# A change to a kernel

A Trainium2 kernel in Tile. Each change is traced through the code before it is run; then its result is given, and at the end why.

## The inputs

From the reference program:

~~~python
D_MODEL = 1024
BATCH = 1
SEQ = 1024
DEPTH = 1
DEC_BATCH = 8
DEC_SEQ = 8
PAST_LEN = 8192
PAGE_SIZE = 128
SSD_EXPAND = 2
SSD_WIDTH = SSD_EXPAND * D_MODEL
SSD_HEAD_DIM = 64
SSD_HEADS = SSD_WIDTH // SSD_HEAD_DIM
SSD_GROUPS = 8
SSD_HEADS_PER_GROUP = SSD_HEADS // SSD_GROUPS
SSD_STATE = 128
SSD_CONV = 4
SSD_CHUNK = 128
SSD_CONV_DIM = SSD_WIDTH + 2 * SSD_GROUPS * SSD_STATE
S5_WIDTH = D_MODEL
S5_GROUP_SIZE = 16
S5_GROUPS = S5_WIDTH // S5_GROUP_SIZE
S5_STATE = 64
DT_MIN = 0.001
DT_MAX = 0.1
NORM_EPS = 1e-6
PROJ_SIZES = (SSD_WIDTH, SSD_CONV_DIM, SSD_HEADS, S5_WIDTH, S5_WIDTH, D_MODEL, D_MODEL)
PROJ_DIM = sum(PROJ_SIZES)
kernel_name = 'hybrid_ssd_s5_gated_decode_step'
_first_inputs = setup_inputs
_narrow_inputs = setup_inputs
~~~

## The kernel

This version passes the check below. Parts that the changes do not touch are left out, as marked.

~~~python
import math
from contextlib import ExitStack
import numpy as np
import concourse.bacc as bacc
import concourse.bass as bass
import concourse.tile as tile
from concourse import mybir
from concourse.bass_utils import run_bass_kernel_spmd
F32 = mybir.dt.float32
F32R = mybir.dt.float32r
I32 = mybir.dt.int32
AF = mybir.ActivationFunctionType
ALU = mybir.AluOpType
MUL, ADD, SUB, MAX, MIN = ALU.mult, ALU.add, ALU.subtract, ALU.max, ALU.min
P = 128
TOK = 1088
BLOCKS = ((0, 512), (512, 288), (800, 288))
HALF, QTR = 544, 272
LAG = 4
RATE_S5, RATE_SSD = 1.45, 1.5
WARM = 14
EPS = 1e-6
NOSYNC = mybir.DependencyInfo(mybir.DependencyClass.NoSync, mybir.DependencyReason.DATA)
NEG = -1e30
W_GLU, W_DS5, W_DSSD, W_OUT = 80, 88, 96, 112
C_ID, C_TRI, C_NEG, C_STRI, C_SNEG, C_SBLK, C_SB8, C_EYE, C_ONE, C_R4 = 0, 128, 256, 384, 448, 512, 576, 584, 600, 728
NCONST = 732
K_NW, K_CW, K_CB, K_SNW, K_BG, K_DS, K_D5, K_DTB, K_AL, K_FW = 0, 8, 136, 168, 184, 192, 208, 216, 248, 280
NPACK = 288
class Ordered:
    def __init__(self, tc, engine):
        self.tc, self.engine, self.last = tc, engine, None
    def __getattr__(self, name):
        f = getattr(self.engine, name)
        def call(*args, **kw):
            ins = f(*args, **kw).ins
            if self.last is not None:
                self.tc.add_manual_dep(ins, self.last.name, NOSYNC, reason="order")
            self.last = ins
        return call
class Kernel:
    def __init__(self, ctx, tc, a):
        self.ctx, self.tc, self.a, self.nc = ctx, tc, a, tc.nc
        self.n = 0
        self.pe = Ordered(tc, tc.nc.tensor)
        self.sync0 = Ordered(tc, tc.nc.sync)
        self.side = []
        self.credit = 0.0
    def pool(self, name, side=None, **kw):
        p = self.tc.tile_pool(name=name, bufs=1, side=side, reuse_waits="tile", **kw)
        return p
    def name(self, s):
        self.n += 1
        return f"{s}_{self.n}"
    def t(self, pool, shape, tag, bufs=1, dt=F32):
        return pool.tile(shape, dt, tag=tag, bufs=bufs, name=self.name(tag))
    def mm(self, *args, **kw):
        self.pe.matmul(*args, **kw)
    def tr(self, *args):
        self.pe.transpose(*args)
    def psum(self, tag):
        bufs = {"d": 3, "t": 2, "y": 2, "s": 1}[tag]
        return self.pp.tile([P, 512], F32, tag=tag, bufs=bufs, name=self.name("ps" + tag))
    def rsqrt_steps(self, pool, v, shape, tag, V):
        y = self.t(pool, shape, tag + "y")
        w = self.t(pool, shape, tag + "w")
        V.tensor_scalar(y.bitcast(I32), v.bitcast(I32), 1, None, op0=ALU.logical_shift_right)
        yield y
        V.tensor_scalar(y.bitcast(I32), y.bitcast(I32), -1, 0x5F3759DF, op0=MUL, op1=ADD)
        yield y
        V.tensor_scalar(v, v, -0.5, None, op0=MUL)
        yield y
        for _ in range(3):
            V.tensor_tensor(w, v, y, op=MUL)
            yield y
            V.tensor_tensor(w, w, y, op=MUL)
            yield y
            V.scalar_tensor_tensor(y, w, 1.5, y, op0=ADD, op1=MUL)
            yield y
    def rsqrt(self, pool, v, shape, tag, V=None):
        for y in self.rsqrt_steps(pool, v, shape, tag, V or self.nc.vector):
            pass
        return y
    def weights(self, idx, sync=None, S=None, V=None, width=P):
        nc = self.nc
        raw = self.t(self.wp, [P, 8, width], "raw", 2)
        hi = self.t(self.wp, [P, 8, width], "whi", 2, F32R)
        lo = self.t(self.wp, [P, 8, width], "wlo", 2, F32R)
        (sync or nc.sync).dma_start(raw, self.a["wt"][idx] if idx is not None else self.a["wdt"])
        if S is None:
            self.split((hi, lo, raw), nc.scalar, nc.vector)
        return hi, lo, raw
    @staticmethod
    def split(w, S, V):
        hi, lo, raw = w
        S.copy(hi, raw)
        V.tensor_tensor(lo, raw, hi.bitcast(F32), op=SUB)
    def dense(self, idx, xh, xl, evac, width=P, blocks=BLOCKS, w=None):
        wh, wl, _ = w or self.weights(idx, width=width)
        n = 8
        for bi, (b0, nb) in enumerate(blocks):
            ps = self.psum("d")
            for k in range(n):
                for j, (l, m) in enumerate(((wh, xh), (wl, xh), (wh, xl))):
                    self.mm(ps[:width, :nb], l[:, k % 8], m[k][:, b0:b0 + nb],
                            start=k == 0 and j == 0, stop=k == n - 1 and j == 2)
            evac(bi, b0, nb, ps[:width, :nb])
            yield
    def drive(self, main, rate=0.0):
        for _ in main:
            self.credit += rate
            while self.credit >= 1:
                self.credit -= 1
                self.stage()
    def stage(self):
        while self.side:
            try:
                next(self.side[0])
                return True
            except StopIteration:
                self.side.pop(0)
        return False
    def flush(self):
        while self.stage():
            pass
        self.credit = 0.0
    def cmul(self, E, tmp, shape, ore, oim, ar, ai, br, bi, tag="cm"):
        for o, x, y, op in ((ore, br, bi, SUB), (oim, bi, br, ADD)):
            t1 = self.t(tmp, shape, tag + "1")
            t2 = self.t(tmp, shape, tag + "2")
            E.tensor_tensor(t1, ar, x, op=MUL)
            E.tensor_tensor(t2, ai, y, op=MUL)
            E.tensor_tensor(o, t1, t2, op=op)
    def setup(self):
        nc, ctx = self.nc, self.ctx
        self.cp = ctx.enter_context(self.pool("const", side="left"))
        self.wp = ctx.enter_context(self.pool("weights", side="left"))
        self.sg = ctx.enter_context(self.pool("stage", side="left"))
        self.pp = ctx.enter_context(self.pool("psum", space=bass.MemoryType.PSUM))
        self.dp = ctx.enter_context(self.tc.tile_pool(name="dram", bufs=1, space=bass.MemoryType.DRAM))
        self.cn = self.t(self.cp, [P, NCONST], "cn")
        self.pk = self.t(self.cp, [P, NPACK], "pk")
        cn = self.cn
        self.ident = cn[:, C_ID:C_ID + P]
        self.tri = cn[:, C_TRI:C_TRI + P]
        self.neg = cn[:, C_NEG:C_NEG + P]
        self.ones = cn[:, C_ONE:C_ONE + P]
        self.d = {}
        for nm, sh in (("cs", [32, TOK]), ("yz", [16, P, TOK]), ("ssq", [8, TOK]), ("rs", [8, TOK]),
                       ("sz5", [8, P, TOK]), ("ta", [8, P, TOK]), ("tb", [8, P, TOK]), ("mb", [8, P, TOK])):
            self.d[nm] = [self.dp.tile(sh[1:], F32, tag=f"{nm}{i}", name=f"d_{nm}{i}") for i in range(sh[0])] \
                if len(sh) == 3 else self.dp.tile(sh, F32, tag=nm, name=f"d_{nm}")
    def zt(self):
        return self.t(self.sg, [P, 512], "zt", 3)
    def norm_in(self, tiles, dst):
        nc, a, pk = self.nc, self.a, self.pk
        V, S, G = Ordered(self.tc, nc.vector), Ordered(self.tc, nc.scalar), Ordered(self.tc, nc.gpsimd)
        self.hh = [self.t(self.hp, [P, TOK], f"hh{k}", dt=F32R) for k in range(8)]
        self.hl = [self.t(self.hp, [P, TOK], f"hl{k}", dt=F32R) for k in range(8)]
        with ExitStack() as st:
            p0 = st.enter_context(self.pool("p0", side="left"))
            sync = self.sync0
            wu = self.t(p0, [P, P], "wu")
            G.memset(wu, 0.0)
            on = self.t(p0, [P, 32], "on")
            G.memset(on, 1.0)
            acc = self.psum("s")
            for _ in range(WARM):
                self.mm(acc[:, :P], wu, wu, start=True, stop=True)
            xr = {}
            def load(h, k):
                x = xr[h, k] = self.t(p0, [P, HALF], "x", 16)
                sync.dma_start(x, a["xt"][:, k, HALF * h:HALF * h + HALF])
            def weight(idx):
                raw = self.t(self.wp, [P, 8, P], "raw", 2)
                sync.dma_start(raw, a["wt"][idx])
                return self.t(self.wp, [P, 8, P], "whi", 2, F32R), self.t(self.wp, [P, 8, P], "wlo", 2, F32R), raw
            sync.dma_start(pk, a["pk"])
            ws = [weight(tiles[0])]
            load(0, 0)
            load(0, 1)
            ws.append(weight(tiles[1]))
            for k in range(2, 8):
                load(0, k)
            sync.dma_start(self.cn, a["cn"])
            for k in range(8):
                load(1, k)
            nw = lambda k: pk[:, K_NW + k:K_NW + k + 1]
            sl = lambda h: slice(HALF * h, HALF * h + HALF)
            sq = {}
            def split(k, h, E=V):
                x, hi, lo = xr[h, k], self.hh[k][:, sl(h)], self.hl[k][:, sl(h)]
                S.activation(hi, x, AF.Copy, scale=nw(k))
                E.scalar_tensor_tensor(lo, x, nw(k), hi.bitcast(F32), op0=MUL, op1=SUB)
            def square(k, h, E):
                t = sq[h, k] = self.t(p0, [P, HALF], "sq", 8)
                if E is S:
                    S.activation(t, xr[h, k], AF.Square)
                else:
                    E.tensor_tensor(t, xr[h, k], xr[h, k], op=MUL)
            W = HALF // 4
            def add(k, h):
                for j in range(4):
                    self.mm(acc[32 * j:32 * j + 32, :W], on, sq[h, k][:, W * j:W * j + W], start=k == 0, stop=k == 7)
            bank = {}
            def product(j, h, k):
                wh, wl, _ = ws[j]
                for b in range(2):
                    if k == 0:
                        bank[j, h, b] = self.psum("tdyddtydtdyddtyd"[4 * h + 2 * (j % 2) + b])
                    c = slice(HALF * h + QTR * b, HALF * h + QTR * b + QTR)
                    for i, (l, m) in enumerate(((wh, self.hh), (wl, self.hh), (wh, self.hl))):
                        self.mm(bank[j, h, b][:, :QTR], l[:, k], m[k][:, c], start=k + i == 0, stop=k == 7 and i == 2)
            rsb = self.t(p0, [P, TOK], "rsb")
            half = {}
            def norms(h):
                v = self.t(p0, [P, W], "v", 2)
                V.tensor_scalar(v, acc[:, :W], 1.0 / 1024, EPS, op0=MUL, op1=ADD)
                yield
                for rs in self.rsqrt_steps(p0, v, [P, W], "r", V):
                    yield
                ex = half[h] = self.t(p0, [P, 4, W], "ex", 2)
                V.tensor_tensor(ex, rs.unsqueeze(1).to_broadcast([P, 4, W]),
                                self.cn[:, C_R4:C_R4 + 4].unsqueeze(2).to_broadcast([P, 4, W]), op=MUL)
            def spread(h):
                for b in range(2):
                    ps = self.psum("y")
                    self.mm(ps[:, :QTR], self.ones, half[h][:, 2 * b:2 * b + 2].rearrange("p j w -> p (j w)"), start=True, stop=True)
                    S.copy(rsb[:, HALF * h + QTR * b:HALF * h + QTR * b + QTR], ps[:, :QTR])
            def gates(h):
                todo = []
                for j in range(2):
                    for b in range(2):
                        c = slice(HALF * h + QTR * b, HALF * h + QTR * b + QTR)
                        z, th = self.t(p0, [P, QTR], "z", 4), self.t(p0, [P, QTR], "th", 4)
                        V.tensor_tensor(z, bank[j, h, b][:, :QTR], rsb[:, c], op=MUL)
                        S.activation(th, z, AF.Tanh, scale=0.5)
                        todo.append((j, c, z, th))
                        yield
                for j, c, z, th in todo:
                    V.scalar_tensor_tensor(z, th, 1.0, z, op0=ADD, op1=MUL)
                    sync.dma_start(dst[j][:, c], z)
                    yield
            def scale(k, h):
                (G if k % 2 else V).tensor_tensor(xr[h, k], xr[h, k], rsb[:, sl(h)], op=MUL)
            def finish(h):
                scale(0, h)
                for k in range(8):
                    if k < 7:
                        scale(k + 1, h)
                        yield
                    split(k, h)
                    yield
            def weight_split(j, k0, k1):
                wh, wl, raw = (x[:, k0:k1] for x in ws[j])
                S.copy(wh, raw)
                V.tensor_tensor(wl, raw, wh.bitcast(F32), op=SUB)
            def mix(*gens, n=(1, 1)):
                gens = list(gens)
                while any(gens):
                    for i, g in enumerate(gens):
                        for _ in range(n[i]):
                            if g and next(g, 1):
                                gens[i] = None
                                break
            def some(g, n):
                for _ in range(n):
                    next(g, None)
            weight_split(0, 0, 2)
            split(0, 0)
            weight_split(0, 2, 8)
            split(1, 0)
            weight_split(1, 0, 8)
            for k in range(2, 8):
                split(k, 0)
            for k in range(8):
                square(k, 0, S if k in (3, 5, 7) else G)
            for k in range(5):
                split(k, 1)
            for j, k in ((0, 0), (0, 1), (1, 0), (1, 1)):
                product(j, 0, k)
            for k in range(2, 8):
                product(0, 0, k)
                product(1, 0, k)
                if k > 3:
                    add(k - 4, 0)
            for k in range(4, 8):
                add(k, 0)
            nA = norms(0)
            some(nA, 3)
            for k in range(5, 8):
                some(nA, 2)
                split(k, 1)
            some(nA, 99)
            for k in range(8):
                square(k, 1, S if k in (3, 5, 7) else G)
            for k in range(6):
                product(0, 1, k)
            spread(0)
            for k in range(6, 8):
                product(0, 1, k)
            gA = gates(0)
            some(gA, 8)
            for k in range(8):
                add(k, 1)
            nB, fA = norms(1), finish(0)
            ws.append(weight(tiles[2]))
            weight_split(2, 0, 8)
            mix(nB, fA)
            for k in range(6):
                product(1, 1, k)
            spread(1)
            for k in range(6, 8):
                product(1, 1, k)
            ws.append(weight(tiles[3]))
            some(fA, 4)
            gB = gates(1)
            some(gB, 8)
            weight_split(3, 0, 8)
            some(fA, 99)
            for _ in finish(1):
                pass
        for h in range(2):
            for k in range(8 + LAG):
                for j, kk in ((2, k), (3, k - LAG)):
                    if 0 <= kk < 8:
                        product(j, h, kk)
                        if kk == 7:
                            for b in range(2):
                                self.silu_evac(dst[j], HALF * h + QTR * b, bank[j, h, b][:, :QTR])
                if h == 1 and k % 2:
                    yield
    def decays(self, p):
        nc, pk, cn = self.nc, self.pk, self.cn
        V, S = nc.vector, nc.scalar
        cp = self.cp
        W = 288
        keep = lambda nm, w=W: self.t(cp, [P, w], nm)
        self.dt, self.ncs, self.dec = keep("dt"), keep("ncs"), keep("dec")
        self.etot, self.etots = keep("etot", 256), keep("etots", 256)
        if True:
            dts = self.t(p, [32, 1115], "xc", 8)
            b1, b2 = (self.t(p, [P, TOK], "ysb", 2) for _ in range(2))
            yield from self.dense(None, self.hh, self.hl,
                                  lambda bi, b0, nb, ps: S.copy(dts[:, b0:b0 + nb], ps), width=32)
            yield
            ps = self.psum("t")
            for c in range(9):
                n = P if c < 8 else 64
                self.tr(ps[:n, c * 32:(c + 1) * 32], dts[:, c * P:c * P + n], self.ident[:32, :32])
            dt = self.dt
# ... lines 352 to 409 left out
    def conv_tile(self, p, idx, mt, out):
        nc = self.nc
        V, S, G = nc.vector, nc.scalar, nc.gpsimd
# ... lines 413 to 416 left out
        def evac(bi, b0, nb, ps):
            if bi < 2:
                S.copy(xp[:, 3 + b0:3 + b0 + nb], ps)
            else:
# ... lines 421 to 424 left out
                xc = self.t(p, [P, 1115], "xc", 8)
                cw = lambda j: self.cwh[:, mt * 4 + j:mt * 4 + j + 1]
                W = 1112
                S.activation(xc[:, :W], xp[:, 3:], AF.Identity, bias=self.cwh[:, 128 + mt:129 + mt], scale=cw(3))
                for j in (2, 1, 0):
                    V.scalar_tensor_tensor(xc[:, :W], xp[:, j:j + W], cw(j), xc[:, :W], op0=MUL, op1=ADD)
                S.activation(xp[:, :W], xc[:, :W], AF.Tanh)
                V.scalar_tensor_tensor(xc[:, :W], xp[:, :W], 1.0, xc[:, :W], op0=ADD, op1=MUL)
                out.append(xc)
        yield from self.dense(idx, self.hh, self.hl, evac)
    def gate_tile(self, p, idx, out):
        nc = self.nc
        sz = self.t(p, [P, TOK], "sz", 3)
        out.append(sz)
        def evac(bi, b0, nb, ps):
            th = self.zt()
            nc.scalar.activation(th[:, :nb], ps, AF.Tanh, scale=0.5)
            nc.vector.scalar_tensor_tensor(sz[:, b0:b0 + nb], th[:, :nb], 1.0, ps, op0=ADD, op1=MUL)
        yield from self.dense(idx, self.hh, self.hl, evac)
    def silu_evac(self, dst, b0, ps):
        nc, nb = self.nc, ps.shape[1]
        th = self.zt()
        nc.scalar.activation(th[:, :nb], ps, AF.Tanh, scale=0.5)
        nc.vector.scalar_tensor_tensor(th[:, :nb], th[:, :nb], 1.0, ps, op0=ADD, op1=MUL)
        nc.sync.dma_start(dst[:, b0:b0 + nb], th[:, :nb])
    def silu_out(self, idx, dst):
        yield from self.dense(idx, self.hh, self.hl, lambda bi, b0, nb, ps: self.silu_evac(dst, b0, ps))
    def tanh_out(self, idx, dst):
        nc = self.nc
        def evac(bi, b0, nb, ps):
            th = self.zt()
            nc.scalar.activation(th[:, :nb], ps, AF.Tanh, scale=0.5)
            nc.sync.dma_start(dst[:, b0:b0 + nb], th[:, :nb])
        yield from self.dense(idx, self.hh, self.hl, evac)
    def ssd(self, p, g, xcs, szs):
        nc, a = self.nc, self.a
        V, S, G = nc.vector, nc.scalar, nc.gpsimd
        x0, x1, Bc, Cc = xcs
        ys = [self.t(p, [P, TOK], "ysb", 2) for _ in range(2)]
        h4 = lambda x: x.rearrange("p (h q) -> p h q", h=4)
        s0 = self.t(p, [P, 8, 256], "s0")
        nc.sync.dma_start(s0, a["s0"][g])
        state = [None]
        chunk = {}
        def prepare(c):
            smp = c == 8
            L = 64 if smp else P
# ... lines 472 to 543 left out
        def round_(r):
            L, hc, cl, xs, ea, m, bt, xdt, xd, bx = chunk[8]
            for tag, b in (("s", 4 * r), ("t", 4 * r + 2)):
                sp = self.psum(tag)
                for j in range(2):
                    self.mm(sp[:, 256 * j:256 * j + 256], bx[:, b + j], xd[:64], start=True, stop=True)
                sv = s0[:, b:b + 2].rearrange("p b q -> p (b q)")
                V.tensor_tensor(sv, sv, sp, op=ADD)
# ... lines 552 to 567 left out
        ps = self.psum("s")
# ... lines 569 to 576 left out
    def s5_params(self, p, px):
        nc, a = self.nc, self.a
        V, S, G = nc.vector, nc.scalar, nc.gpsimd
# ... lines 580 to 612 left out
        step, _ = exp(x, 32, "ex1", False)
# ... lines 614 to 625 left out
        def reduce(x):
            n = tm("rn", 32)
            V.tensor_scalar(n, x, 1.0 / two_pi, 12582912.0, op0=MUL, op1=ADD)
            V.tensor_scalar(n, n, 12582912.0, None, op0=SUB)
            for c in (c1, c2, c3):
                V.scalar_tensor_tensor(x, n, -c, x, op0=MUL, op1=ADD)
# ... lines 632 to 636 left out
        V.tensor_scalar(h, ang, 0.5, None, op0=MUL)
        V.tensor_tensor(h2, h, h, op=MUL)
# ... lines 639 to 641 left out
        V.scalar_tensor_tensor(sn, sn, 1.0, h, op0=ADD, op1=MUL)
# ... lines 643 to 647 left out
        V.scalar_tensor_tensor(sin, cs, 1.0, sn, op0=ADD, op1=MUL)
        V.tensor_scalar(sin, sin, 2.0, None, op0=MUL)
        V.scalar_tensor_tensor(cm1, sn, -2.0, sn, op0=MUL, op1=MUL)
        V.tensor_scalar(cos, cm1, 1.0, None, op0=ADD)
        yield
        a_re, a_im = tm("a_re"), tm("a_im")
        V.tensor_tensor(a_re, mag, cos, op=MUL)
        V.tensor_tensor(a_im, mag, sin, op=MUL)
# ... lines 656 to 659 left out
        V.tensor_tensor(den, lr, lr, op=MUL)
        V.tensor_tensor(t2, li, li, op=MUL)
        V.tensor_tensor(den, den, t2, op=ADD)
# ... lines 663 to 680 left out
        for lo, n in ((1, 1), (2, 2), (4, 3)):
# ... lines 682 to 701 left out
        for lo, hi, n, o in ((1, 1, 1, 2), (1, 2, 1, 3), (2, 2, 1, 4), (1, 4, 3, 5)):
# ... lines 703 to 705 left out
    def u_tile(self, p, i):
        nc = self.nc
        S = nc.scalar
        ub = self.t(p, [P, 8, 136], "ub", 1)
        def evac(bi, b0, nb, ps):
            npr = min(nb, 1024 - b0)
            S.copy(ub[:, :, 8 + b0 // 8:8 + (b0 + npr) // 8], ps[:, :npr].rearrange("p (c j) -> p j c", j=8))
            if npr < nb:
                S.copy(ub[:, :, 0:8], ps[:, npr:].rearrange("p (c j) -> p j c", j=8))
                nc.sync.dma_start(self.ud[i].rearrange("(j k) g c -> (k g) j c", j=8), ub)
        yield from self.dense(48 + i, self.hh, self.hl, evac)
    def s5(self, p):
        nc, a = self.nc, self.a
        V, S, G = nc.vector, nc.scalar, nc.gpsimd
        B = [dict() for _ in range(9)]
        def kernels(i):
# ... lines 722 to 724 left out
            gd = self.dp.tile([P, 240], F32, tag=f"gd{i}", name=f"d_gd{i}")
# ... lines 726 to 728 left out
            CA = self.t(p, [P, 2, 4, 9, 16], "CA", 2)
# ... lines 730 to 766 left out
        def inputs(i):
            b = B[i]
            ps4 = slice(4 * i, 4 * i + 4)
            U = b["U"] = self.t(p, [P, 8, 136], "U")
# ... lines 771 to 830 left out
        def run(g, n):
            for _ in range(n):
                next(g)
                yield
# ... lines 835 to 855 left out
    def gelu_tile(self, p, i):
        nc = self.nc
        V, S = nc.vector, nc.scalar
        yl = self.t(p, [P, 8, 136], "yl", 2)
        nc.sync.dma_start(yl, self.yd[i].rearrange("(i k) g c -> (k g) i c", i=8))
        yg = self.t(p, [P, TOK], "yg", 1)
        S.activation(yg[:, :1024].rearrange("p (c j) -> p j c", j=8), yl[:, :, 8:], AF.Gelu_apprx_tanh)
        S.activation(yg[:, 1024:].rearrange("p (c j) -> p j c", j=8), yl[:, :, :8], AF.Gelu_apprx_tanh)
        S.copy(self.yh[i], yg)
        V.tensor_tensor(self.yl[i], yg, self.yh[i].bitcast(F32), op=SUB)
    def glu(self, p, gh, gl):
        nc, pk = self.nc, self.pk
        V, S, G = nc.vector, nc.scalar, nc.gpsimd
        bh = self.t(p, [P, 8], "bh")
        V.tensor_scalar(bh, pk[:, K_BG:K_BG + 8], 0.5, None, op0=MUL)
        for m in range(8):
# ... lines 872 to 875 left out
            G.tensor_tensor(sz, sz, y, op=MUL)
            def evac(bi, b0, nb, ps):
                sl = slice(b0, b0 + nb)
                t = self.zt()[:, :nb]
                S.activation(t, ps, AF.Tanh, scale=0.5, bias=bh[:, m:m + 1])
                V.scalar_tensor_tensor(t, t, 1.0, sz[:, sl], op0=ADD, op1=MUL)
                S.activation(gh[m][:, sl], t, AF.Copy, scale=0.25)
                V.scalar_tensor_tensor(gl[m][:, sl], t, 0.25, gh[m][:, sl].bitcast(F32), op0=MUL, op1=SUB)
            yield from self.dense(W_GLU + m, self.yh, self.yl, evac)
    def down_s5(self, gh, gl):
        nc = self.nc
        for m in range(8):
            def evac(bi, b0, nb, ps):
                sl = slice(b0, b0 + nb)
                tb = self.zt()[:, :nb]
                nc.sync.dma_start(tb, self.d["tb"][m][:, sl])
                nc.vector.scalar_tensor_tensor(tb, tb, 1.0, ps, op0=ADD, op1=MUL)
                nc.sync.dma_start(self.d["mb"][m][:, sl], tb)
            yield from self.dense(W_DS5 + m, gh, gl, evac)
    def group_norms(self, p):
        nc = self.nc
        V = nc.vector
        v = self.t(p, [P, 68], "gv")
        flat = lambda d: d.rearrange("g t -> (g t)").rearrange("(p c) -> p c", c=68)
        nc.sync.dma_start(v, flat(self.d["ssq"]))
        V.tensor_scalar(v, v, 1.0 / 256, EPS, op0=MUL, op1=ADD)
        r = self.rsqrt(p, v, [P, 68], "gn")
        nc.sync.dma_start(flat(self.d["rs"]), r)
    def yn_block(self, p, t0, hs, ls):
        nc = self.nc
        V, S = nc.vector, nc.scalar
# ... lines 907 to 919 left out
    def down_ssd(self, p, t0, yn, mh, ml):
        nc = self.nc
        V, S = nc.vector, nc.scalar
# ... lines 923 to 941 left out
    def out_proj(self, p, t0, mh, ml, last):
        nc, a = self.nc, self.a
        V, S, G = nc.vector, nc.scalar, nc.gpsimd
# ... lines 945 to 947 left out
        acc = [None, None]
        W = QTR // 4
        todo = []
        def add(q, m, sq):
            if m == 0:
                acc[q] = self.psum("y")
            for j in range(4):
                self.mm(acc[q][32 * j:32 * j + 32, :W], self.ones[:, :32], sq[:, W * j:W * j + W], start=m == 0, stop=m == 7)
        def finish(q):
            v = self.t(p, [P, W], "fv", 2)
            V.tensor_scalar(v, acc[q][:, :W], 1.0 / 1024, EPS, op0=MUL, op1=ADD)
            rs = self.rsqrt(p, v, [P, W], "fr")
            ex = self.t(p, [P, 4, W], "fx")
            V.tensor_tensor(ex, rs.unsqueeze(1).to_broadcast([P, 4, W]),
                            self.cn[:, C_R4:C_R4 + 4].unsqueeze(2).to_broadcast([P, 4, W]), op=MUL)
            yield
            rp = self.psum("t")
            self.mm(rp[:, :QTR], self.ones, ex.rearrange("p j w -> p (j w)"), start=True, stop=True)
            rc = self.zt()
            S.copy(rc[:, :QTR], rp[:, :QTR])
            for i in (5, 0, 1, 2, 6, 3, 4, 7):
                fw, o = self.pk[:, K_FW + i:K_FW + i + 1], xo[q][:, i]
                if i < 5:
                    V.scalar_tensor_tensor(o, o, fw, rp[:, :QTR], op0=MUL, op1=MUL)
                else:
                    G.tensor_scalar(o, o, fw, 1.0, op0=MUL, op1=MUL)
                    G.tensor_tensor(o, o, rc[:, :QTR], op=MUL)
                nc.sync.dma_start(a["y"][:, i, t0 + QTR * q:t0 + QTR * q + QTR], o)
        ws = {}
# ... lines 977 to 979 left out
        for m, q in order:
            if m not in ws:
                ws[m] = self.weights(W_OUT + m)
            def evac(_, b0, nb, ps):
                o = xo[q][:, m]
                V.tensor_tensor(o, o, ps, op=ADD)
                sq = self.zt()
                S.activation(sq[:, :nb], o, AF.Square)
                if todo:
                    add(*todo.pop())
                todo.append((q, m, sq))
# ... lines 991 to 997 left out
        def end():
            add(*todo.pop())
            for q in (1,) if last else (0, 1):
                f = finish(q)
                next(f)
                yield
                for _ in f:
                    pass
        self.ending = end()
    def build(self):
# ... lines 1008 to 1011 left out
        self.ud = [self.dp.tile([P, 8, 136], F32, tag=f"ud{i}", name=f"d_ud{i}") for i in range(8)]
        self.yd = [self.dp.tile([P, 8, 136], F32, tag=f"yd{i}", name=f"d_yd{i}") for i in range(8)]
        p = left.enter_context(self.pool("s5", side="left"))
        start = self.norm_in([56, 57, 58, 59], self.d["sz5"])
        next(start)
        with ExitStack() as sx:
            self.side = [self.s5_params(p, sx.enter_context(self.pool("s5x", side="left")))]
            self.drive(start, 2.0)
            self.flush()
        py = left.enter_context(self.pool("s5y", side="left"))
        for i in range(8):
            if i == 1:
                self.side = [self.s5(py)]
            self.drive(self.u_tile(py, i), RATE_S5)
        for m in range(4, 8):
            self.drive(self.silu_out(56 + m, self.d["sz5"][m]), RATE_S5)
        for m in range(8):
            self.drive(self.tanh_out(64 + m, self.d["ta"][m]), RATE_S5)
        self.flush()
        left.close()
        self.cst = self.t(self.cp, [P, 32, 8, 3], "cst")
        nc.sync.dma_start(self.cst, a["cst"])
        self.cwh = self.t(self.cp, [P, 160], "cwh")
        nc.vector.tensor_scalar(self.cwh, self.pk[:, K_CW:K_CW + 160], 0.5, None, op0=MUL)
        p = left.enter_context(self.pool("ssd", side="left"))
        self.cso = self.t(p, [P, 32, 9, 3], "cso")
        dec = self.decays(p)
        for _ in range(3):
            next(dec)
        self.side = [dec]
        for g in range(8):
            xcs, szs = [], []
            for j in range(4):
                self.drive(self.conv_tile(p, 6 * g + j, (2 * g, 2 * g + 1, 16 + g, 24 + g)[j], xcs), RATE_SSD)
            for j in range(2):
                self.drive(self.gate_tile(p, 6 * g + 4 + j, szs), RATE_SSD)
# ... lines 1048 to 1100 left out
    same = j[:, None] // 8 == j[None, :] // 8
# ... lines 1102 to 1110 left out
_PERM = (np.arange(8)[:, None, None] * 128 + np.arange(8)[None, None, :] * 16 + np.arange(16)[None, :, None]).reshape(-1)
def _tiles(w):
    K, M = w.shape
    return w.reshape(K // P, P, M // P, P).transpose(2, 1, 0, 3)
def _pairs(v):
    r = v.reshape((32, 2) + v.shape[1:])
    return np.ascontiguousarray(r.transpose((1, 2, 0) + tuple(range(3, r.ndim))).reshape((P, 32) + v.shape[2:]))
# ... lines 1118 to 1131 left out
    wt = np.ascontiguousarray(np.concatenate([wi, glu, ds5, dss, _tiles(f(w_out)[0])]))
    wdt = np.ascontiguousarray(w[:, 6144:6176].reshape(8, P, 32).transpose(1, 0, 2))
    col = lambda v: np.asarray(v).reshape(-1, P).T
    pk = np.zeros((P, NPACK), np.float32)
# ... lines 1136 to 1153 left out
    xt = x.T.reshape(8, P, TOK).transpose(1, 0, 2)
    return {"wt": wt, "wdt": wdt, "xt": xt, "cn": _consts(), "pk": pk, "cst": cst, "s0": s0,
            "s5p": s5p, "s5b": s5b, "s5c": s5c, "s5s": s5s}
_OUTS = {"y": (P, 8, TOK), "conv": (P, 32, 9, 3), "ssm_p": (8, P, 256), "ssm_s": (8, P, 8, 256), "s5o": (P, 2, 32, 9)}
def host_out(r):
    y = np.asarray(r["y"]).transpose(2, 1, 0).reshape(TOK, 1024)
    cv = np.asarray(r["conv"]).transpose(2, 3, 1, 0).reshape(9, 3, 4096)
    sp = np.asarray(r["ssm_p"]).transpose(0, 2, 1).reshape(1, 1, 32, 64, P)
    ss = np.asarray(r["ssm_s"]).transpose(2, 0, 3, 1).reshape(1, 8, 32, 64, P)
    s5 = np.asarray(r["s5o"]).reshape(2, 64, 2, 32, 9).transpose(2, 4, 3, 0, 1).reshape(2, 9, 64, 64)
    c = np.ascontiguousarray
    return (c(y[:1024].reshape(1, 1024, 1024)), c(y[1024:].reshape(8, 8, 1024)), c(cv[:1][None]), c(sp),
            c(s5[0, 8:][None]), c(s5[1, 8:][None]), c(cv[1:][None]), c(ss), c(s5[0, :8][None]), c(s5[1, :8][None]))
def build(tc, nc, a, **kw):
    with ExitStack() as ctx:
        Kernel(ctx, tc, a).build(**kw)
def kernel(**inputs):
    arrays = {k: np.ascontiguousarray(v) for k, v in host_in(**inputs).items()}
    nc = bacc.Bacc("TRN2", target_bir_lowering=False, num_devices=1)
    a = {k: nc.dram_tensor(k, v.shape, mybir.dt.from_np(v.dtype), kind="ExternalInput").ap() for k, v in arrays.items()}
    for k, s in _OUTS.items():
        a[k] = nc.dram_tensor(k, s, F32, kind="ExternalOutput").ap()
    with tile.TileContext(nc) as tc:
        build(tc, nc, a)
    r = run_bass_kernel_spmd(nc, [arrays], core_ids=[0])
    return host_out(r.results[0])
~~~

## The check

Each version is built for the chip and then run in the instruction-level simulator with its race detector on. The run must end, and the outputs must be finite and agree with the reference within bounds. A version can fail by a data race, a semaphore race, a deadlock, NaN or inf, wrong values, a read of memory that it has not written, or a refusal by the build. The simulator fills memory that was never written with NaN and refuses most reads of bytes that still belong to an earlier tile. Tile gives a tile its slot at its first write; tiles of one tag take their slots in the order in which the code first writes them, while other ready work may be reordered; a deadlock over slots is found when the kernel is built. The race detector takes semaphore waits and drains, with what follows from them, as order. Queue order serves between TensorE's matmuls and transposes, except in the row-tile case below; on another engine it does not order a compute instruction's write after an earlier compute instruction's read, whatever the distance. It also counts as data races, when nothing orders them, two engines on one PSUM bank and 32-partition quadrant, reads included; two matmuls from different row tiles of one tiling mode into one bank and quadrant; and two Pool instructions in which different Q7 cores both read or both write the same 16 partitions, the cores being counted from each operand's start partition. A wait on an engine's compute instruction covers its earlier compute instructions. Most reads of SBUF or PSUM bytes last written under another tensor's name are refused, padding included.

## Change 1, to the kernel above

~~~diff
--- before.py
+++ after.py
@@ -16,9 +16,9 @@
 TOK = 1088
 BLOCKS = ((0, 512), (512, 288), (800, 288))
 HALF, QTR = 544, 272
-LAG = 4
+RAW = 4
 RATE_S5, RATE_SSD = 1.45, 1.5
-WARM = 14
+WARM = 8
 EPS = 1e-6
 NOSYNC = mybir.DependencyInfo(mybir.DependencyClass.NoSync, mybir.DependencyReason.DATA)
 NEG = -1e30
@@ -155,181 +155,191 @@
     def norm_in(self, tiles, dst):
         nc, a, pk = self.nc, self.a, self.pk
         V, S, G = Ordered(self.tc, nc.vector), Ordered(self.tc, nc.scalar), Ordered(self.tc, nc.gpsimd)
+        sync = self.sync0
         self.hh = [self.t(self.hp, [P, TOK], f"hh{k}", dt=F32R) for k in range(8)]
         self.hl = [self.t(self.hp, [P, TOK], f"hl{k}", dt=F32R) for k in range(8)]
+        ws, bank, raw = {}, {}, {}
+        W = HALF // 4
+        nw = lambda k: pk[:, K_NW + k:K_NW + k + 1]
+        sl = lambda h: slice(HALF * h, HALF * h + HALF)
+        part = lambda h, b: slice(HALF * h + QTR * b, HALF * h + QTR * b + QTR)
+        def weight(j, cuts=(0, 8)):
+            ws[j] = [self.t(self.wp, [P, 8, P], tag, 2, dt) for tag, dt in (("whi", F32R), ("wlo", F32R), ("raw", F32))]
+            for k in zip(cuts, cuts[1:]):
+                sync.dma_start(ws[j][2][:, slice(*k)], a["wt"][tiles[j]][:, slice(*k)])
+                yield
+        def weight_split(j, k0, k1):
+            wh, wl, wr = (x[:, k0:k1] for x in ws[j])
+            S.copy(wh, wr)
+            V.tensor_tensor(wl, wr, wh.bitcast(F32), op=SUB)
+        def product(j, h, k):
+            wh, wl, _ = ws[j]
+            for b in range(2):
+                if k == 0:
+                    bank[j, h, b] = self.psum("tdyddtyd"[4 * h + 2 * (j % 2) + b])
+                for i, (l, m) in enumerate(((wh, self.hh), (wl, self.hh), (wh, self.hl))):
+                    self.mm(bank[j, h, b][:, :QTR], l[:, k], m[k][:, part(h, b)], start=k + i == 0, stop=k == 7 and i == 2)
+        def pair(j, h, lag):
+            for k in range(8 + lag):
+                if k < 8:
+                    product(j, h, k)
+                if k >= lag:
+                    product(j + 1, h, k - lag)
+                for jj, kk in ((j, k), (j + 1, k - lag)):
+                    if kk == 7:
+                        for b in range(2):
+                            ps = bank[jj, h, b][:, :QTR]
+                            if jj < RAW:
+                                raw[jj, h, b] = self.t(p0, [P, QTR], "z", 12)
+                                S.copy(raw[jj, h, b], ps)
+                            else:
+                                self.silu_evac(dst[jj], HALF * h + QTR * b, ps)
+                yield
+        def some(g, n):
+            for _ in range(n):
+                next(g, None)
         with ExitStack() as st:
             p0 = st.enter_context(self.pool("p0", side="left"))
-            sync = self.sync0
             wu = self.t(p0, [P, P], "wu")
             G.memset(wu, 0.0)
             on = self.t(p0, [P, 32], "on")
             G.memset(on, 1.0)
-            acc = self.psum("s")
+            acc = [self.psum("s"), None]
             for _ in range(WARM):
-                self.mm(acc[:, :P], wu, wu, start=True, stop=True)
-            xr = {}
+                self.mm(acc[0][:, :P], wu, wu, start=True, stop=True)
+            xr, sq, half = {}, {}, {}
+            rsb = self.t(p0, [P, TOK], "rsb")
             def load(h, k):
-                x = xr[h, k] = self.t(p0, [P, HALF], "x", 16)
-                sync.dma_start(x, a["xt"][:, k, HALF * h:HALF * h + HALF])
-            def weight(idx):
-                raw = self.t(self.wp, [P, 8, P], "raw", 2)
-                sync.dma_start(raw, a["wt"][idx])
-                return self.t(self.wp, [P, 8, P], "whi", 2, F32R), self.t(self.wp, [P, 8, P], "wlo", 2, F32R), raw
-            sync.dma_start(pk, a["pk"])
-            ws = [weight(tiles[0])]
-            load(0, 0)
-            load(0, 1)
-            ws.append(weight(tiles[1]))
-            for k in range(2, 8):
-                load(0, k)
-            sync.dma_start(self.cn, a["cn"])
-            for k in range(8):
-                load(1, k)
-            nw = lambda k: pk[:, K_NW + k:K_NW + k + 1]
-            sl = lambda h: slice(HALF * h, HALF * h + HALF)
-            sq = {}
-            def split(k, h, E=V):
-                x, hi, lo = xr[h, k], self.hh[k][:, sl(h)], self.hl[k][:, sl(h)]
-                S.activation(hi, x, AF.Copy, scale=nw(k))
-                E.scalar_tensor_tensor(lo, x, nw(k), hi.bitcast(F32), op0=MUL, op1=SUB)
+                xr[h, k] = self.t(p0, [P, HALF], "x", 16)
+                sync.dma_start(xr[h, k], a["xt"][:, k, sl(h)])
+            def split_hi(k, h):
+                S.activation(self.hh[k][:, sl(h)], xr[h, k], AF.Copy, scale=nw(k))
+            def split_lo(k, h):
+                V.scalar_tensor_tensor(self.hl[k][:, sl(h)], xr[h, k], nw(k), self.hh[k][:, sl(h)].bitcast(F32), op0=MUL, op1=SUB)
             def square(k, h, E):
-                t = sq[h, k] = self.t(p0, [P, HALF], "sq", 8)
+                t = sq[h, k] = self.t(p0, [P, HALF], "sq", 6)
                 if E is S:
                     S.activation(t, xr[h, k], AF.Square)
                 else:
                     E.tensor_tensor(t, xr[h, k], xr[h, k], op=MUL)
-            W = HALF // 4
             def add(k, h):
+                if k == 0 and h:
+                    acc[h] = self.psum("s")
                 for j in range(4):
-                    self.mm(acc[32 * j:32 * j + 32, :W], on, sq[h, k][:, W * j:W * j + W], start=k == 0, stop=k == 7)
-            bank = {}
-            def product(j, h, k):
-                wh, wl, _ = ws[j]
-                for b in range(2):
-                    if k == 0:
-                        bank[j, h, b] = self.psum("tdyddtydtdyddtyd"[4 * h + 2 * (j % 2) + b])
-                    c = slice(HALF * h + QTR * b, HALF * h + QTR * b + QTR)
-                    for i, (l, m) in enumerate(((wh, self.hh), (wl, self.hh), (wh, self.hl))):
-                        self.mm(bank[j, h, b][:, :QTR], l[:, k], m[k][:, c], start=k + i == 0, stop=k == 7 and i == 2)
-            rsb = self.t(p0, [P, TOK], "rsb")
-            half = {}
+                    self.mm(acc[h][32 * j:32 * j + 32, :W], on, sq[h, k][:, W * j:W * j + W], start=k == 0, stop=k == 7)
             def norms(h):
                 v = self.t(p0, [P, W], "v", 2)
-                V.tensor_scalar(v, acc[:, :W], 1.0 / 1024, EPS, op0=MUL, op1=ADD)
-                yield
-                for rs in self.rsqrt_steps(p0, v, [P, W], "r", V):
+                V.tensor_scalar(v, acc[h][:, :W], 1.0 / 1024, EPS, op0=MUL, op1=ADD)
+                rs = self.rsqrt(p0, v, [P, W], "r", V)
+                half[h] = self.t(p0, [P, 4, W], "ex", 2)
+                V.tensor_tensor(half[h], rs.unsqueeze(1).to_broadcast([P, 4, W]),
+                                self.cn[:, C_R4:C_R4 + 4].unsqueeze(2).to_broadcast([P, 4, W]), op=MUL)
+            def spread(h, b):
+                ps = self.psum("s")
+                self.mm(ps[:, :QTR], self.ones, half[h][:, 2 * b:2 * b + 2].rearrange("p j w -> p (j w)"), start=True, stop=True)
+                S.copy(rsb[:, part(h, b)], ps[:, :QTR])
+            def gates(h, js):
+                for j in js:
+                    for b in range(2):
+                        z, th = raw[j, h, b], self.t(p0, [P, QTR], "th", 2)
+                        G.tensor_tensor(z, z, rsb[:, part(h, b)], op=MUL)
+                        S.activation(th, z, AF.Tanh, scale=0.5)
+                        V.scalar_tensor_tensor(z, th, 1.0, z, op0=ADD, op1=MUL)
+                        sync.dma_start(dst[j][:, part(h, b)], z)
+            def finish(h):
+                def scale(k):
+                    (G if k % 2 else V).tensor_tensor(xr[h, k], xr[h, k], rsb[:, sl(h)], op=MUL)
+                scale(0)
+                scale(1)
+                for k in range(8):
+                    if k < 6:
+                        scale(k + 2)
+                    split_hi(k, h)
+                    split_lo(k, h)
                     yield
-                ex = half[h] = self.t(p0, [P, 4, W], "ex", 2)
-                V.tensor_tensor(ex, rs.unsqueeze(1).to_broadcast([P, 4, W]),
-                                self.cn[:, C_R4:C_R4 + 4].unsqueeze(2).to_broadcast([P, 4, W]), op=MUL)
-            def spread(h):
-                for b in range(2):
-                    ps = self.psum("y")
-                    self.mm(ps[:, :QTR], self.ones, half[h][:, 2 * b:2 * b + 2].rearrange("p j w -> p (j w)"), start=True, stop=True)
-                    S.copy(rsb[:, HALF * h + QTR * b:HALF * h + QTR * b + QTR], ps[:, :QTR])
-            def gates(h):
-                todo = []
-                for j in range(2):
-                    for b in range(2):
-                        c = slice(HALF * h + QTR * b, HALF * h + QTR * b + QTR)
-                        z, th = self.t(p0, [P, QTR], "z", 4), self.t(p0, [P, QTR], "th", 4)
-                        V.tensor_tensor(z, bank[j, h, b][:, :QTR], rsb[:, c], op=MUL)
-                        S.activation(th, z, AF.Tanh, scale=0.5)
-                        todo.append((j, c, z, th))
-                        yield
-                for j, c, z, th in todo:
-                    V.scalar_tensor_tensor(z, th, 1.0, z, op0=ADD, op1=MUL)
-                    sync.dma_start(dst[j][:, c], z)
-                    yield
-            def scale(k, h):
-                (G if k % 2 else V).tensor_tensor(xr[h, k], xr[h, k], rsb[:, sl(h)], op=MUL)
-            def finish(h):
-                scale(0, h)
-                for k in range(8):
-                    if k < 7:
-                        scale(k + 1, h)
-                        yield
-                    split(k, h)
-                    yield
-            def weight_split(j, k0, k1):
-                wh, wl, raw = (x[:, k0:k1] for x in ws[j])
-                S.copy(wh, raw)
-                V.tensor_tensor(wl, raw, wh.bitcast(F32), op=SUB)
-            def mix(*gens, n=(1, 1)):
-                gens = list(gens)
-                while any(gens):
-                    for i, g in enumerate(gens):
-                        for _ in range(n[i]):
-                            if g and next(g, 1):
-                                gens[i] = None
-                                break
-            def some(g, n):
-                for _ in range(n):
-                    next(g, None)
+            w0 = weight(0, (0, 2, 8))
+            sync.dma_start(pk[:, :8], a["pk"][:, :8])
+            next(w0)
+            load(0, 0)
+            next(w0)
+            load(0, 1)
+            some(weight(1), 1)
+            for k in range(2, 8):
+                load(0, k)
+            sync.dma_start(self.cn, a["cn"])
+            sync.dma_start(pk[:, 8:], a["pk"][:, 8:])
+            for k in range(8):
+                load(1, k)
             weight_split(0, 0, 2)
-            split(0, 0)
+            split_hi(0, 0)
+            split_lo(0, 0)
             weight_split(0, 2, 8)
-            split(1, 0)
+            split_hi(1, 0)
+            split_lo(1, 0)
             weight_split(1, 0, 8)
             for k in range(2, 8):
-                split(k, 0)
+                split_hi(k, 0)
+                split_lo(k, 0)
             for k in range(8):
                 square(k, 0, S if k in (3, 5, 7) else G)
-            for k in range(5):
-                split(k, 1)
-            for j, k in ((0, 0), (0, 1), (1, 0), (1, 1)):
-                product(j, 0, k)
-            for k in range(2, 8):
-                product(0, 0, k)
-                product(1, 0, k)
-                if k > 3:
-                    add(k - 4, 0)
-            for k in range(4, 8):
-                add(k, 0)
-            nA = norms(0)
-            some(nA, 3)
-            for k in range(5, 8):
-                some(nA, 2)
-                split(k, 1)
-            some(nA, 99)
             for k in range(8):
-                square(k, 1, S if k in (3, 5, 7) else G)
+                split_hi(k, 1)
+                split_lo(k, 1)
             for k in range(6):
-                product(0, 1, k)
-            spread(0)
-            for k in range(6, 8):
-                product(0, 1, k)
-            gA = gates(0)
-            some(gA, 8)
+                square(k, 1, G)
+            A = pair(0, 0, 2)
+            some(A, 4)
             for k in range(8):
-                add(k, 1)
-            nB, fA = norms(1), finish(0)
-            ws.append(weight(tiles[2]))
+                some(A, 1)
+                if k > 1:
+                    add(k - 2, 0)
+            some(A, 9)
+            add(6, 0)
+            add(7, 0)
+            norms(0)
+            some(weight(2), 1)
+            some(weight(3), 1)
+            A = pair(0, 1, 2)
+            for k in range(10):
+                some(A, 1)
+                if k in (4, 5):
+                    spread(0, k - 4)
+                if k >= 6:
+                    add(2 * k - 12, 1)
+                    add(2 * k - 11, 1)
+                if k == 6:
+                    square(6, 1, S)
+                    square(7, 1, S)
+            some(A, 9)
+            norms(1)
             weight_split(2, 0, 8)
-            mix(nB, fA)
-            for k in range(6):
-                product(1, 1, k)
-            spread(1)
-            for k in range(6, 8):
-                product(1, 1, k)
-            ws.append(weight(tiles[3]))
-            some(fA, 4)
-            gB = gates(1)
-            some(gB, 8)
+            A = pair(2, 0, 4)
+            gates(0, (0, 1))
+            some(A, 1)
             weight_split(3, 0, 8)
-            some(fA, 99)
+            for k in range(1, 12):
+                some(A, 1)
+                if k in (5, 6):
+                    spread(1, k - 5)
+            some(A, 9)
+            gates(1, (0, 1))
+            gates(0, (2, 3))
+            fA = finish(0)
+            A = pair(2, 1, 4)
+            for k in range(12):
+                some(A, 1)
+                some(fA, 1)
+            some(A, 9)
+            some(weight(4), 1)
+            some(weight(5), 1)
+            weight_split(4, 0, 8)
+            gates(1, (2, 3))
+            weight_split(5, 0, 8)
             for _ in finish(1):
                 pass
+        yield
         for h in range(2):
-            for k in range(8 + LAG):
-                for j, kk in ((2, k), (3, k - LAG)):
-                    if 0 <= kk < 8:
-                        product(j, h, kk)
-                        if kk == 7:
-                            for b in range(2):
-                                self.silu_evac(dst[j], HALF * h + QTR * b, bank[j, h, b][:, :QTR])
-                if h == 1 and k % 2:
-                    yield
+            yield from pair(4, h, 4)
     def decays(self, p):
         nc, pk, cn = self.nc, self.pk, self.cn
         V, S = nc.vector, nc.scalar
@@ -441,12 +451,12 @@
             nc.scalar.activation(th[:, :nb], ps, AF.Tanh, scale=0.5)
             nc.vector.scalar_tensor_tensor(sz[:, b0:b0 + nb], th[:, :nb], 1.0, ps, op0=ADD, op1=MUL)
         yield from self.dense(idx, self.hh, self.hl, evac)
-    def silu_evac(self, dst, b0, ps):
+    def silu_evac(self, dst, b0, ps, sync=None):
         nc, nb = self.nc, ps.shape[1]
         th = self.zt()
         nc.scalar.activation(th[:, :nb], ps, AF.Tanh, scale=0.5)
         nc.vector.scalar_tensor_tensor(th[:, :nb], th[:, :nb], 1.0, ps, op0=ADD, op1=MUL)
-        nc.sync.dma_start(dst[:, b0:b0 + nb], th[:, :nb])
+        (sync or nc.sync).dma_start(dst[:, b0:b0 + nb], th[:, :nb])
     def silu_out(self, idx, dst):
         yield from self.dense(idx, self.hh, self.hl, lambda bi, b0, nb, ps: self.silu_evac(dst, b0, ps))
     def tanh_out(self, idx, dst):
@@ -1012,19 +1022,19 @@
         self.ud = [self.dp.tile([P, 8, 136], F32, tag=f"ud{i}", name=f"d_ud{i}") for i in range(8)]
         self.yd = [self.dp.tile([P, 8, 136], F32, tag=f"yd{i}", name=f"d_yd{i}") for i in range(8)]
         p = left.enter_context(self.pool("s5", side="left"))
-        start = self.norm_in([56, 57, 58, 59], self.d["sz5"])
+        start = self.norm_in([56 + m for m in range(6)], self.d["sz5"])
         next(start)
         with ExitStack() as sx:
             self.side = [self.s5_params(p, sx.enter_context(self.pool("s5x", side="left")))]
-            self.drive(start, 2.0)
+            self.drive(start, 0.5)
+            for m in range(6, 8):
+                self.drive(self.silu_out(56 + m, self.d["sz5"][m]), 1.0)
             self.flush()
         py = left.enter_context(self.pool("s5y", side="left"))
         for i in range(8):
             if i == 1:
                 self.side = [self.s5(py)]
             self.drive(self.u_tile(py, i), RATE_S5)
-        for m in range(4, 8):
-            self.drive(self.silu_out(56 + m, self.d["sz5"][m]), RATE_S5)
         for m in range(8):
             self.drive(self.tanh_out(64 + m, self.d["ta"][m]), RATE_S5)
         self.flush()
~~~

### Trace

1. Hunks in order.
- Constants: `LAG` is replaced by `RAW = 4`; `WARM` goes from 14 to 8.
- `norm_in`: six weight tiles; `weight`, `product` and `pair` move outside the `p0` scope. PSUM tags come from "tdyddtyd" plus "s" (`acc[0]`, `acc[1]`, `spread`). Tag "z" has 12 bufs, "th" 2, "sq" drops from 8 to 6, "x" stays 16. `pk` loads in two parts. `gates` multiplies on GpSimd. V, S, G, PE and `sync0` each remain one ordered chain.
- `silu_evac`: an optional `sync` argument, which no caller passes.
- `build`: tiles 56 to 61 go through `norm_in`; `silu_out` for 62 and 63 moves inside the `s5x` scope.

2. Does "sq" with 6 slots close for half 0? The first writes go in code order: `sq[0,0..7]`, then `sq[1,0..5]` on G. `sq[0,6]` (G) needs the slot that `add(0,0)` releases. `sq[0,7]` (S) needs the one that `add(1,0)` releases. In the PE chain, `some(A, 4)` emits pair steps 0 to 3. Loop trips k=0,1,2 emit steps 4, 5, 6, and trip k=2 then emits `add(0,0)`. Those products read `hh`/`hl` of half 0 and weights 0 and 1, whose S and V instructions all precede the squares. Trip k=3 emits step 7, then `add(1,0)`. Step 7's products also precede `add(1,0)` and need only half 0 splits. Its `S.copy(raw[0,0,b], ps)` sits on S behind `square(7,0,S)`, but no PE instruction ahead of `add(1,0)` reads that copy. So `add(1,0)` runs and S moves on.

3. Half 1 of "sq". `sq[1,0..5]` take the slots of `sq[0,2..7]`, released by `add(2..7,0)`. Trips k=4..7 emit `add(2..5,0)`; `add(6,0)` and `add(7,0)` follow. `add(6,0)` reads `sq[0,6]`, which G writes before `sq[1,0]`, so G's chain is consistent. After this, all six slots hold `sq[1,0..5]`.

4. The loop `for k in range(10)` over `pair(0, 1, 2)`. Trip k=6 emits `add(0,1)` and `add(1,1)`, then creates `sq[1,6]` and `sq[1,7]` on S in the two slots just released. Trip 7 emits `add(2,1)`, `add(3,1)`; trip 8 emits `add(4,1)`, `add(5,1)`; trip 9 emits `add(6,1)`, `add(7,1)`. Every key exists before use. On S, `square(6,1,S)` follows the `spread(0,·)` copies, and PE's `add(0,1)` waits on those earlier copies only.

5. Tag "s" has one buffer. The tile order is `acc[0]` (warm-up, adds of half 0, read by `norms(0)`), `spread(0,0)` at k=4, `spread(0,1)` at k=5, `acc[1]` at k=6 (`if k == 0 and h`), then `spread(1,0)` and `spread(1,1)` after `norms(1)`. Each tile's last reader is emitted before the next tile's first write. The four `add` matmuls go to partitions 32j, separate quadrants, each with `start=k == 0`. The Trainium skill, PSUM — Partial Sum Buffer, states that groups in different quadrants of one bank are independent, so these starts do not clear each other.

6. Banks for `product` (d 3, t 2, y 2). Half 0 gives j even t,d and j odd y,d. Half 1 gives j even d,t and j odd y,d.
- `pair(0,0)` holds t1, d1, y1, d2.
- `pair(0,1)` takes d3 and t2 at step 0, y2 and a fourth d at step 2; that d reuses the slot of `bank[0,0,1]`, already copied out.
- `pair(2,0)` takes t and d, released by the copies of `bank[0,0,0]` and `bank[1,0,1]`.

At most two d tiles are open per pair, and `spread` no longer takes "y". With `start=k + i == 0`, each bank holds one group.

7. Tag "z" with 12 bufs. The tiles are 4 from `pair(0,0)`, 4 from `pair(0,1)`, 4 from `pair(2,0)` and 4 from `pair(2,1)`, 16 in all. The last four need releases; `gates(0,(0,1))`, `gates(1,(0,1))` and `gates(0,(2,3))`, with their DMAs, are emitted before `pair(2,1)`. `pair(4,h)` has `jj < RAW` false, so it never touches the closed `p0`.

8. Is the normalisation consistent across the overwrite of `hh`? Tiles 0 to 3 multiply x·nw unnormalised, and `gates` applies `rsb[:, part(h, b)]` per token. `finish(0)` rewrites `hh[k][:, sl(0)]` after `pair(2,0)` has been drained by `some(A, 9)`, and it interleaves with `pair(2,1)`, which reads `sl(1)` only. Twelve `some(fA, 1)` calls cover its 8 steps. `finish(1)` follows the drained `pair(2,1)`. `pair(4,h)` then reads normalised data and uses `silu_evac`, giving (tanh(z/2)+1)·z, the same form as `gates`. `scale` covers k=0,1, then k+2 for k<6, so each of 0 to 7 is scaled once and before its split. `gates(1,·)` comes after both `spread(1,·)` at k=5,6.

9. Weight slots, 2 per tag.
- `weight(2)` and `weight(3)` DMAs need "raw" released by `weight_split(0/1)`, emitted earlier.
- `weight_split(2)` needs "whi" of tile 0, last read in `pair(0,1)`, emitted before it.
- `weight_split(3)` is emitted after step 0 of `pair(2,0,4)`; tile 3 is first read at step 4.
- Tiles 4 and 5 are split after `pair(2,1)` drains.
- On `sync0`, the `weight(4)` DMA follows the `gates(0,(2,3))` stores and precedes the `gates(1,(2,3))` stores; for its "raw" slot it waits only on `weight_split(2)`.
- `w0` issues cuts 0:2 and 2:8 with two `next` calls, matching `weight_split(0,0,2)` and `weight_split(0,2,8)`.

10. `pk`. `nw(k)` reads columns 0 to 7, covered by `pk[:, :8]`; `pk[:, 8:]` covers 8 to 287. `cn` is loaded before `norms` reads `C_R4` and before `spread` reads `ones`.

11. New GpSimd work. `G.tensor_tensor(z, z, rsb[:, part(h, b)])` has only SBUF operands: `z` is the ScalarE copy out of PSUM, so the ban on GpSimd touching PSUM is met. All operands start at partition 0, so each Q7 core keeps its own 16 partitions. Each bank now has one reader, `S.copy`, before release.

12. Space in `p0`, bytes per partition.
- Old: wu 512, on 128, x 34816, sq 17408, rsb 4352, v 1088, ry and rw 1088, ex 4352, z 4352, th 4352, total 72448.
- New: sq 13056, z 13056, th 2176, the rest unchanged, total 74624.

Growth is 2176 bytes. The chip-wide total cannot be formed, because the lines of `build` that create `hp` and the sizes in `s5_params` are left out.

13. `build`. `next(start)` now stops at the bare `yield` after `p0` closes. `drive(start, 0.5)` runs 24 steps, and `silu_out` for 6 and 7 takes "d" banks and weight slots released by `pair(4,·)`. All of `sz5[0..7]` is written: 0 to 3 by `gates`, 4 and 5 by `pair(4,h)`, 6 and 7 here. `s5_params` finishes inside `sx`, before `flush`. Its PSUM use, if any, lies in omitted lines.

14. Weighing. No cycle over slots, unwritten read or scaling error follows from the printed lines. The riskiest new access is `square(7,0,S)` waiting on a six-slot tag ahead of the whole S chain; it is closed by `add(k - 2, 0)` at k=3, which depends on no later S instruction. The residual risks are the 2176 extra bytes and the changed interleaving with `s5_params`. The forecast is a pass.

Verdict before the run: it passes the check (chance of passing: 77 in 100).

### Result

The version passed the check.

## Why change 1 passed

A near version deadlocked:

~~~text
DeadlockException: Deadlock detected!
Tile psd_82_481 (needed by I-482, InstMatmult from kernel.py::36) is waiting for a slot of tag 'd' of pool 'psum' (bufs=3); all of that tag's slots are held by psd_62_295, psd_64_315, psd_79_457.
Tile sq_59_287 (needed by I-288, InstActivation from kernel.py::36) is waiting for a slot of tag 'sq' of pool 'p0' (bufs=6); all of that tag's slots are held by sq_53_275, sq_54_277, sq_55_279, sq_56_281, sq_57_283, sq_58_285.
If the tiles on a line above must be live at the same time, raise bufs= for their tag or give some of them another tag.
  line 1183, in kernel: with tile.TileContext(nc) as tc:
~~~

From that version to this one:

~~~diff
--- before.py
+++ after.py
@@ -286,6 +286,6 @@
                 split_hi(k, 1)
                 split_lo(k, 1)
-            for k in range(8):
-                square(k, 1, S if k > 4 else G)
+            for k in range(6):
+                square(k, 1, G)
             A = pair(0, 0, 2)
             some(A, 4)
@@ -308,4 +308,7 @@
                     add(2 * k - 12, 1)
                     add(2 * k - 11, 1)
+                if k == 6:
+                    square(6, 1, S)
+                    square(7, 1, S)
             some(A, 9)
             norms(1)
~~~

The tightest place is tag "sq", cut from 8 to 6 slots. The deciding rule comes from the code and Tile's slot rule: a tile gets its slot at its first write, and `Ordered` chains every later instruction issued through the same wrapper behind it.

After `add(7, 0)` the six slots go to `sq[1,0..5]`. The seventh tile of half 1 needs `add(0, 1)`. The lines `for k in range(6): square(k, 1, G)` and `if k == 6: square(6, 1, S)` place that ScalarE write after `add(0, 1)` and `add(1, 1)`, and after every `S.copy(raw[jj, h, b], ps)` of `pair(0, 0, 2)`.

The near version emitted all eight squares before that pair. Its message shows sq_59_287 (I-288, `square(6, 1, S)`: the counter in `name` numbers the eight squares of half 1 from 53 to 60) waiting on six holders, sq_53_275 to sq_58_285. The PSUM copies stood behind it on ScalarE, so psd_62_295 and psd_64_315 (`bank[0,0,1]` and `bank[1,0,1]`, by the same counter) were never released. With psd_79_457 they filled the 3 "d" slots. I-482, the first matmul into `bank[1,1,1]` at step 2 of `pair(0, 1, 2)`, blocked the TensorE chain ahead of `add(0, 1)`, which closed the cycle. Tile found it while building, so no program resulted. A chip run of the passing version: not run.

The trace in hindsight. Steps 4 and 6 decided it: `sq[1,6]` follows `add(0,1)`, and the fourth "d" tile finds a bank already copied out.

Step 4, "waits on those earlier copies only", is false. `add(0,1)` also needs `sq[1,0]` from G and, through TensorE order, the half 1 splits and a "d" slot freed by a copy of `pair(0, 0, 2)`. That is the edge of the near deadlock.

Step 11, "Each bank now has one reader", is false. Banks of tiles 4 and 5 have two readers in `silu_evac`, ordered through `th`.

Step 14 ranked `square(7,0,S)` riskiest; the near run points at `square(6, 1, S)`. Steps 12 and 13 rested on left-out lines; the pass settles the space and `s5_params` doubts for the check.

To carry over. When a tag's bufs shrink on engines held in fixed instruction order, find for each tile beyond the slot count the reader that frees its slot. Then check that this reader needs nothing queued behind the waiting write, PSUM evacuations that free another tag's slots included.
